# FFN phase: one rotating free list for the up-projection slots, wider weight staging in the down projection, and an issue-order edge in the operand preparation

A Trainium2 kernel in Tile, reviewed for correctness before it was run.

## The reference

~~~python
import jax, jax.numpy as jnp
from jax import lax
import numpy as np
D_MODEL = 1024
BATCH = 1
SEQ = 1024
DEPTH = 1
CHUNK = 64
Q_BLOCK = 128
CONV_DIM = D_MODEL // 2
CONV_WIDTH = 3
N_HEADS = 8
NOPE_DIM = 64
ROPE_DIM = 32
V_DIM = 64
Q_LORA = 384
KV_LORA = 256
ROPE_THETA = 10000.0
D_FF = 2816
PLE_DIM = 256
EPS = 1e-6
QK_DIM = NOPE_DIM + ROPE_DIM
SPLIT_SIZES = (CONV_DIM, CONV_DIM, CONV_DIM, Q_LORA, KV_LORA, ROPE_DIM, D_MODEL, D_MODEL)
N_IN = CONV_DIM * 3 + Q_LORA + KV_LORA + ROPE_DIM + 2 * D_MODEL
kernel_name = "hybrid_conv_mla_gated_stream_block"
def _rmsnorm(x, g):
    xf = x.astype(jnp.float32)
    y = xf * lax.rsqrt(jnp.mean(xf * xf, axis=-1, keepdims=True) + EPS)
    return (y * g.astype(jnp.float32)).astype(x.dtype)
def _causal_dwconv3(x, w):
    s = x.shape[1]
    xp = jnp.pad(x, ((0, 0), (CONV_WIDTH - 1, 0), (0, 0)))
    return xp[:, 0:s] * w[0] + xp[:, 1:s + 1] * w[1] + xp[:, 2:s + 2] * w[2]
def _rope(x, positions):
    half = ROPE_DIM // 2
    inv = 1.0 / (ROPE_THETA ** (jnp.arange(half, dtype=jnp.float32) * (2.0 / ROPE_DIM)))
    ang = positions.astype(jnp.float32)[..., None] * inv
    cos = jnp.cos(ang)[:, :, None, :]
    sin = jnp.sin(ang)[:, :, None, :]
    xf = x.astype(jnp.float32)
    x1, x2 = xf[..., :half], xf[..., half:]
    return jnp.concatenate([x1 * cos - x2 * sin, x2 * cos + x1 * sin], axis=-1).astype(x.dtype)
def _chunk_causal_attention(q, k, v):
    bsz, s, h, dqk = q.shape
    nblk = s // Q_BLOCK
    scale = dqk ** -0.5
    k_chunk = jnp.arange(s) // CHUNK
    qb = q.reshape(bsz, nblk, Q_BLOCK, h, dqk).transpose(1, 0, 2, 3, 4)
    kf = k.astype(jnp.float32)
    vf = v.astype(jnp.float32)
    neg = jnp.finfo(jnp.float32).min
    def one_block(args):
        qi, bi = args
        q_chunk = (bi * Q_BLOCK + jnp.arange(Q_BLOCK)) // CHUNK
        mask = k_chunk[None, :] <= q_chunk[:, None]
        sc = jnp.einsum('bqhd,bkhd->bhqk', qi.astype(jnp.float32), kf) * scale
        sc = jnp.where(mask[None, None], sc, neg)
        pr = jax.nn.softmax(sc, axis=-1)
        return jnp.einsum('bhqk,bkhd->bqhd', pr, vf)
    out = lax.map(one_block, (qb, jnp.arange(nblk)))
    return out.transpose(1, 0, 2, 3, 4).reshape(bsz, s, h, v.shape[-1]).astype(v.dtype)
def setup_inputs(seed: int = 0) -> dict:
    key = jax.random.key(seed)
    ks = jax.random.split(key, 32)
    L = DEPTH
    f32 = jnp.float32
    def w(k, shape, fan_in):
        return jax.random.normal(k, shape, f32) * (fan_in ** -0.5)
    def gain(k, shape):
        return 1.0 + 0.05 * jax.random.normal(k, shape, f32)
    x = jax.random.normal(ks[0], (BATCH, SEQ, D_MODEL), f32)
    p = jax.random.normal(ks[1], (DEPTH, BATCH, SEQ, PLE_DIM), f32)
    offset = jax.random.randint(ks[2], (BATCH, 1), 0, 4096, dtype=jnp.int32)
    positions = offset + jnp.arange(SEQ, dtype=jnp.int32)[None, :]
    return {
        "x": x,
        "p": p,
        "positions": positions,
        "g_mix_pre": gain(ks[3], (L, D_MODEL)),
        "w_in": w(ks[4], (L, D_MODEL, N_IN), D_MODEL),
        "conv_a_w": w(ks[5], (L, CONV_WIDTH, CONV_DIM), CONV_WIDTH),
        "w_a_out": w(ks[6], (L, CONV_DIM, D_MODEL), CONV_DIM),
        "g_q_lat": gain(ks[7], (L, Q_LORA)),
        "w_q_up": w(ks[8], (L, Q_LORA, N_HEADS * QK_DIM), Q_LORA),
        "g_kv_lat": gain(ks[9], (L, KV_LORA)),
        "w_kv_up": w(ks[10], (L, KV_LORA, N_HEADS * (NOPE_DIM + V_DIM)), KV_LORA),
        "w_b_out": w(ks[11], (L, N_HEADS * V_DIM, D_MODEL), N_HEADS * V_DIM),
        "w_o": w(ks[12], (L, D_MODEL, D_MODEL), D_MODEL),
        "g_mix_post": gain(ks[13], (L, D_MODEL)),
        "g_ffn_pre": gain(ks[14], (L, D_MODEL)),
        "w_ffn_up": w(ks[15], (L, D_MODEL, 2 * D_FF), D_MODEL),
        "conv_ffn_w": w(ks[16], (L, CONV_WIDTH, 2 * D_FF), CONV_WIDTH),
        "b_ffn_conv": 0.01 * jax.random.normal(ks[17], (L, 2 * D_FF), f32),
        "w_ffn_down": w(ks[18], (L, D_FF, D_MODEL), D_FF),
        "g_ffn_post": gain(ks[19], (L, D_MODEL)),
        "w_ple_proj": w(ks[20], (L, PLE_DIM, D_MODEL), PLE_DIM),
        "w_ple_gate": w(ks[21], (L, D_MODEL, D_MODEL), D_MODEL),
        "g_ple_post": gain(ks[22], (L, D_MODEL)),
    }
def reference(x, p, positions, g_mix_pre, w_in, conv_a_w, w_a_out, g_q_lat, w_q_up,
              g_kv_lat, w_kv_up, w_b_out, w_o, g_mix_post, g_ffn_pre, w_ffn_up,
              conv_ffn_w, b_ffn_conv, w_ffn_down, g_ffn_post, w_ple_proj, w_ple_gate,
              g_ple_post):
    bsz, s, _ = x.shape
    split_pts = list(np.cumsum(SPLIT_SIZES)[:-1])
    h = x
    for i in range(DEPTH):
        u = _rmsnorm(h, g_mix_pre[i])
        z = u @ w_in[i]
        a_b, a_c, a_x, q_lat, kv_lat, k_rope, gate_a, gate_b = jnp.split(z, split_pts, axis=-1)
        ya = a_b * _causal_dwconv3(a_c * a_x, conv_a_w[i])
        ya = ya @ w_a_out[i]
        q = (_rmsnorm(q_lat, g_q_lat[i]) @ w_q_up[i]).reshape(bsz, s, N_HEADS, QK_DIM)
        kv = (_rmsnorm(kv_lat, g_kv_lat[i]) @ w_kv_up[i]).reshape(bsz, s, N_HEADS, NOPE_DIM + V_DIM)
        q_nope, q_pe = q[..., :NOPE_DIM], q[..., NOPE_DIM:]
        k_nope, v = kv[..., :NOPE_DIM], kv[..., NOPE_DIM:]
        q_pe = _rope(q_pe, positions)
        k_pe = _rope(k_rope[:, :, None, :], positions)
        q_full = jnp.concatenate([q_nope, q_pe], axis=-1)
        k_full = jnp.concatenate(
            [k_nope, jnp.broadcast_to(k_pe, (bsz, s, N_HEADS, ROPE_DIM))], axis=-1)
        ob = _chunk_causal_attention(q_full, k_full, v).reshape(bsz, s, N_HEADS * V_DIM)
        yb = ob @ w_b_out[i]
        mixed = jax.nn.sigmoid(gate_a) * ya + jax.nn.sigmoid(gate_b) * yb
        h = h + _rmsnorm(mixed @ w_o[i], g_mix_post[i])
        u2 = _rmsnorm(h, g_ffn_pre[i])
        up = _causal_dwconv3(u2 @ w_ffn_up[i], conv_ffn_w[i]) + b_ffn_conv[i]
        f_gate, f_val = up[..., :D_FF], up[..., D_FF:]
        f = (jax.nn.gelu(f_gate, approximate=True) * f_val) @ w_ffn_down[i]
        h = h + _rmsnorm(f, g_ffn_post[i])
        e = p[i] @ w_ple_proj[i]
        g = jax.nn.sigmoid(h @ w_ple_gate[i])
        h = h + _rmsnorm(e * g, g_ple_post[i])
    return h
_drawn_inputs = setup_inputs
def setup_inputs(seed=0):
    import zlib
    import numpy as np
    out = dict(_drawn_inputs(seed))
    spreads = {}
    factors = {'g_q_lat': 8.0, 'g_kv_lat': 8.0, 'b_ffn_conv': 7.772}
    for name, (base, spread) in spreads.items():
        noise = np.random.default_rng([zlib.crc32(name.encode()), seed]).standard_normal(out[name].shape)
        drawn = base * np.exp(spread * noise) if base else spread * noise
        out[name] = __import__('jax').numpy.asarray(drawn.astype(out[name].dtype))
    for name, factor in factors.items():
        out[name] = (out[name] * factor).astype(out[name].dtype)
    return out
~~~

## The kernel before

This version passed the check below.

~~~python
import math
from contextlib import ExitStack
import concourse.bass as bass
import concourse.tile as tile
from concourse import bass_utils, mybir
from concourse._compat import with_exitstack
from concourse.masks import make_identity
F32 = mybir.dt.float32
F32R = mybir.dt.float32r
I32 = mybir.dt.int32
AF = mybir.ActivationFunctionType
ALU = mybir.AluOpType
AX = mybir.AxisListType
P = 128
S = 1024
HALF = 512
D = 1024
NH = 8
EPS = 1e-6
SCALE = 96 ** -0.5
NEG = -3.0e38
MAGIC = 12582912.0
NFF = 22
NSLOT = 51
QUADS = (9, 13, 17, 21, 25, 29, 34, 38)
NBLK = 7
INV_2PI_BITS = 0x28BE60DB9391054A
def _turn_parts(n):
    parts = []
    v = INV_2PI_BITS
    top = 62
    for i in range(n):
        lo = top - 12 * (i + 1)
        parts.append(float((v >> lo) & 0xFFF) * 2.0 ** (lo - 64))
    return parts
COL = {}
_n = 0
for _name, _cnt in (
    ("g_mix_pre", 8), ("g_q_lat", 3), ("g_kv_lat", 2), ("g_mix_post", 8), ("g_ffn_pre", 8),
    ("g_ffn_post", 8), ("g_ple_post", 8), ("conv_a", 12), ("conv_f", 132), ("b_f", 44),
    ("inv", 1), ("sign", 1),
):
    COL[_name] = _n
    _n += _cnt
NVEC = _n
class Ring:
    def __init__(self, items):
        self.items = list(items)
        self.n = 0
    def __call__(self):
        self.n += 1
        return self.items[(self.n - 1) % len(self.items)]
    def become(self, items):
        k = self.n % len(self.items)
        old = self.items[k:] + self.items[:k]
        self.items = [i for i in items if i not in old] + [i for i in old if i in items]
        self.n = 0
@with_exitstack
def kernel_body(
    ctx: ExitStack,
    tc: tile.TileContext,
    x: bass.AP,
    p: bass.AP,
    pos: bass.AP,
    vec: bass.AP,
    w_ple: bass.AP,
    w_in: bass.AP,
    w_aout: bass.AP,
    w_q: bass.AP,
    w_k: bass.AP,
    w_v: bass.AP,
    w_bout: bass.AP,
    w_o: bass.AP,
    w_up: bass.AP,
    w_down: bass.AP,
    w_gate: bass.AP,
    out: bass.AP,
):
    nc = tc.nc
    V, G, A = nc.vector, nc.gpsimd, nc.scalar
    cpool = ctx.enter_context(tc.tile_pool(name="const", bufs=1))
    apool = ctx.enter_context(tc.tile_pool(name="slots", bufs=1, reuse_waits="tile"))
    tiny = ctx.enter_context(tc.tile_pool(name="tiny", bufs=4))
    pspool = ctx.enter_context(tc.tile_pool(name="ps", bufs=1, space=bass.MemoryType.PSUM))
    dram = ctx.enter_context(tc.tile_pool(name="dram", bufs=1, space=bass.MemoryType.DRAM))
    psum = pspool.tile([P, 8 * HALF], F32, name="psum")
    held = [(None, None)] * NSLOT
    quad_of = {b + j: (b, j) for b in QUADS for j in range(4)}
    def slot(i, dt):
        b, j = quad_of.get(i, (i, None))
        if held[b][0] != dt:
            n = S if j is None else 4 * S
            held[b] = (dt, apool.tile([P, n], dt, tag=f"s{b}", name=f"s{b}"))
        t = held[b][1]
        return t if j is None else t[:, j * S : (j + 1) * S]
    def several(slots, dt, h):
        b, j = quad_of[slots[0]]
        slot(slots[0], dt)
        v = held[b][1].rearrange("p (k h n) -> p k h n", k=4, h=2)
        return v[:, j : j + len(slots), h, :]
    def f32(i):
        return slot(i, F32)
    def f32r(i):
        return slot(i, F32R)
    def hs(h):
        return slice(h * HALF, (h + 1) * HALF)
    def single(i, h):
        return f32(i)[:, hs(h)]
    def singles(*slots):
        return [(i, h) for i in slots for h in range(2)]
    def parts(i):
        return f32r(i)[:, hs(0)], f32r(i)[:, hs(1)]
    def f(ap):
        return ap.bitcast(F32)
    def bank(i, n=1):
        return psum[:, i * HALF : (i + n) * HALF]
    vecs = cpool.tile([P, NVEC], F32, name="vecs")
    ones = cpool.tile([P, P], F32, name="ones")
    ident = cpool.tile([P, P], F32, name="ident")
    V.memset(ones, 1.0)
    make_identity(nc, ident)
    def col(name, i=0):
        c = COL[name] + i
        return vecs[:, c : c + 1]
    d_e = dram.tile([8, P, S], F32, name="d_e")
    d_l = dram.tile([6, P, S], F32, name="d_l")
    d_yp = dram.tile([4, P, S], F32, name="d_yp")
    d_ya = dram.tile([8, P, S], F32, name="d_ya")
    d_sg = dram.tile([16, P, S], F32, name="d_sg")
    d_h1 = dram.tile([8, P, S], F32, name="d_h1")
    d_z = dram.tile([NFF, P, S], F32, name="d_z")
    d_f = dram.tile([NFF, P, S], F32, name="d_f")
    d_v = dram.tile([NH, P, 8, P], F32, name="d_v")
    d_trig = dram.tile([2, P, P], F32, name="d_trig")
    wblk = Ring(range(NBLK))
    def split(src, hi, lo, eng=None):
        A.copy(hi, src)
        (eng or V).tensor_sub(lo, src, f(hi))
    def block(src, eng=None, dst=None):
        n = src.shape[1]
        hi, lo = parts(wblk() if dst is None else dst)
        split(src, hi[:, :n], lo[:, :n], eng or G)
        return hi, lo
    def wide(src, eng):
        hi, lo = f32r(wblk()), f32r(wblk())
        split(src, hi, lo, eng)
        return [(hi[:, hs(i)], lo[:, hs(i)]) for i in range(2)]
    def load_w(src, raws, cols=1024, dst=(None, None), eng=None):
        raw = f32(raws())
        nc.sync.dma_start(raw[:, :cols], src)
        return [block(raw[:, c : min(c + HALF, cols)], eng, d) for c, d in zip(range(0, cols, HALF), dst)]
    def load_all(w, raws, others):
        where = [None] * NBLK + list(others)
        return [load_w(w[c], raws, dst=where[2 * c : 2 * c + 2]) for c in range(8)]
    def linear(out_ps, w, wc, X, half, cs=None, start=True, stop=True):
        n = len(X)
        cs = cs or slice(0, HALF)
        for a, (pw, px) in enumerate(((0, 0), (1, 0), (0, 1))):
            for k in range(n):
                c = wc + k * P
                nc.tensor.matmul(
                    out_ps,
                    w[c // HALF][pw][:, c % HALF : c % HALF + P],
                    X[k][half][px][:, cs],
                    start=start and a == 0 and k == 0,
                    stop=stop and a == 2 and k == n - 1,
                )
    def rstd(acc, dim, sb, rb, n=HALF):
        nb = n // P
        sums, R = bank(sb)[:, :nb], bank(rb)[:, :n]
        for j in range(nb):
            nc.tensor.matmul(
                sums[:, j : j + 1], acc[:, j * P : (j + 1) * P], ones[:, 0:1], start=True, stop=True
            )
        v, t, r = (tiny.tile([P, 4], F32, tag=f"rs_{x}", name=f"rs_{x}")[:, :nb] for x in "vtr")
        V.tensor_scalar(v, sums, 1.0 / dim, EPS, op0=ALU.mult, op1=ALU.add)
        A.activation(t, v, AF.Sqrt)
        V.reciprocal(r, t)
        V.tensor_mul(t, r, r)
        V.tensor_mul(t, t, v)
        V.tensor_scalar(t, t, -0.5, 1.5, op0=ALU.mult, op1=ALU.add)
        V.tensor_mul(r, r, t)
        for j in range(nb):
            nc.tensor.transpose(R[:, j * P : (j + 1) * P], r[:, j : j + 1].to_broadcast([P, P]), ident)
        return R
    def square_sum(acc, src, accs, sqs):
        n = src.shape[1]
        sq = single(*(accs if acc is None else sqs)())[:, :n]
        A.activation(sq, src, AF.Square)
        if acc is None:
            return sq
        V.tensor_add(acc, acc, sq)
        return acc
    def x_blocks(u, slots):
        names = ("B11", "B21", "B22", "T2", "T3", "T1", "T4")
        where = {n: slots[4 * i : 4 * i + 4] for i, n in enumerate(names)}
        B = {}
        def operand(name, k0, h, n=2):
            B[name] = [parts(i) for i in where[name]]
            if where[name][0] not in quad_of:
                n = 1
            for i in range(0, 4, n):
                if n == 1:
                    split(single(u[k0 + i], h), *B[name][i], V)
                else:
                    to, of = where[name][i : i + n], u[k0 + i : k0 + i + n]
                    split(several(of, F32, h), several(to, F32R, 0), several(to, F32R, 1), V)
        def first():
            operand("B11", 0, 0)
            operand("B21", 4, 0)
        def sub(dst, a, b):
            d, a_, b_ = (several(u[k : k + 4], F32, h) for k, h in (dst, a, b))
            V.tensor_sub(d, a_, b_)
        def second():
            b11, b12, b21, b22 = (0, 0), (0, 1), (4, 0), (4, 1)
            operand("B22", 4, 1)
            sub(b11, b12, b11)
            sub(b12, b22, b12)
            sub(b22, b22, b11)
            operand("T2", 4, 1)
            sub(b21, b21, b22)
        def third():
            operand("T3", 0, 1)
            operand("T1", 0, 0)
            operand("T4", 4, 0)
        return B, first, second, third
    def prod(pt, w, blk):
        for a, (pw, px) in enumerate(((0, 0), (1, 0), (0, 1))):
            for k in range(4):
                nc.tensor.matmul(
                    pt, w[pw][:, k * P : (k + 1) * P], blk[k][px],
                    start=a == 0 and k == 0, stop=a == 2 and k == 3,
                )
    def first_row(src, B, raws, banks, d11, m1, add=False):
        raw = f32(raws())
        nc.sync.dma_start(raw, src)
        w = wide(raw, V)
        b1, b2 = bank(banks()), bank(banks())
        prod(b1, w[0], B["B11"])
        A.copy(m1, b1)
        prod(b2, w[1], B["B21"])
        if add:
            G.tensor_add(d11, d11, m1)
            V.tensor_add(d11, d11, b2)
        else:
            V.tensor_add(d11, b2, m1)
    def pair(src0, src1, B, raws, banks, out0, out1, early=False, hooks=(), add=None):
        r0, r1 = f32(raws()), f32(raws())
        nc.sync.dma_start(r1, src1)
        nc.sync.dma_start(r0, src0)
        d11, d12, d21, d22 = out0[:, hs(0)], out0[:, hs(1)], out1[:, hs(0)], out1[:, hs(1)]
        a11, a12, a21, a22 = r0[:, hs(0)], r0[:, hs(1)], r1[:, hs(0)], r1[:, hs(1)]
        def times(w, name):
            pt = bank(banks())
            prod(pt, w, B[name])
            return pt
        if not early:
            A11, A12 = wide(r0, V)
        A22 = block(a22, G)
        G.tensor_add(a22, a21, a22)
        G.tensor_sub(a21, a11, a21)
        V.tensor_sub(a11, a22, a11)
        V.tensor_sub(a12, a12, a11)
        S2, S4 = wide(r0, V)
        S3, S1 = wide(r1, V)
        m1, u3 = (d12, d21) if add is None else add
        u2 = m1
        if not early:
            A.copy(m1, times(A11, "B11"))
            V.tensor_add(d11, times(A12, "B21"), m1)
        V.tensor_add(u2, times(S2, "T2"), m1)
        V.tensor_add(u3, times(S3, "T3"), u2)
        if add is not None:
            for d, u_ in ((d22, u3), (d21, u3), (d12, u2)):
                G.tensor_add(d, d, u_)
        pt = times(S1, "T1")
        for hook in hooks[:1]:
            hook()
        V.tensor_add(d22, u3 if add is None else d22, pt)
        V.tensor_add(d12, d12, pt)
        V.tensor_add(d21, d21, times(A22, "T4"))
        pt = times(S4, "B22")
        for hook in hooks[1:]:
            hook()
        V.tensor_add(d12, d12, pt)
    raws = Ring([7, 8, 42, 43])
    mm = Ring(range(6))
    SS, RB = 6, 7
    u = [*range(38, 42), *range(34, 38)]
    ps, rw = [f32(raws()) for _ in range(2)], [f32(raws()) for _ in range(2)]
    pX = [[None, None] for _ in range(2)]
    wple = [[None, None] for _ in range(2)]
    def load_p(h):
        for k in range(2):
            nc.sync.dma_start(ps[k][:, hs(h)], p[k * P : (k + 1) * P, hs(h)])
    def load_wple(c, i):
        nc.sync.dma_start(rw[c][:, hs(i)], w_ple[c][:, hs(i)])
    def load_x(h, ks):
        for k in ks:
            nc.sync.dma_start(single(u[k], h), x[k * P : (k + 1) * P, hs(h)])
    def split_p(h):
        for k in range(2):
            pX[k][h] = parts(21 + 2 * h + k)
            split(ps[k][:, hs(h)], *pX[k][h], V)
    load_p(0)
    load_wple(0, 0)
    A.dma_start(vecs, vec)
    load_x(0, range(4))
    load_wple(0, 1)
    load_x(0, range(4, 8))
    load_p(1)
    for i in range(2):
        load_wple(1, i)
    load_x(1, range(8))
    split_p(0)
    for i in range(2):
        wple[0][i] = block(rw[0][:, hs(i)], V if i == 0 else G)
    split_p(1)
    for i in range(2):
        wple[1][i] = block(rw[1][:, hs(i)], G)
    sqs, accs = Ring(singles(44)), Ring(singles(45))
    es = Ring(range(29, 33))
    B, first, second, third = x_blocks(u, [*range(9, 33), *range(38, 42)])
    for h in range(2):
        acc = None
        for k in range(8):
            acc = square_sum(acc, single(u[k], h), accs, sqs)
        R = rstd(acc, D, SS, RB)
        for k in range(8):
            t = single(u[k], h)
            V.scalar_tensor_tensor(t, t, col("g_mix_pre", k), R, op0=ALU.mult, op1=ALU.mult)
        if h == 0:
            first()
        e_ = [f32(es()) for _ in range(4)]
        for hh in range(2):
            for i in range(4):
                pt = bank(mm())
                linear(pt, wple[h], i * 2 * P, pX, hh)
                A.copy(e_[i][:, hs(hh)], pt)
        for i in range(4):
            A.dma_start(d_e[4 * h + i], e_[i])
    wblk.become([*range(NBLK), 33, 50])
    def gate_pair(i, o, o2, early=False, hooks=()):
        pair(w_in[17 + 2 * i], w_in[18 + 2 * i], B, raws, mm, f32(o), f32(o2), early, hooks)
        for j, o_ in enumerate((o, o2)):
            for h in range(2):
                A.activation(single(o_, h), single(o_, h), AF.Sigmoid)
            A.dma_start(d_sg[2 * i + j], f32(o_))
    early, spilled = [47, 48, 45, 49], 2
    NE = len(early) + spilled
    for i in range(NE):
        o = f32(early[(i - NE) % len(early)])
        first_row(w_in[17 + 2 * i], B, raws, mm, o[:, hs(0)], o[:, hs(1)])
        if i < spilled:
            nc.sync.dma_start(d_z[i], o)
    second()
    third()
    others = Ring([44, 46])
    for n, i in enumerate([*range(spilled, NE), *range(spilled)]):
        o = early[n % len(early)]
        if n >= len(early):
            nc.sync.dma_start(f32(o), d_z[i])
        gate_pair(i, o, others(), True)
    def rotary_tables():
        tb = iter(range(11))
        def tt():
            i = next(tb)
            return f32(36 + i // 8)[:, (i % 8) * P : (i % 8 + 1) * P]
        posi = tt().bitcast(I32)
        A.dma_start(posi, pos)
        ang, ahr, al, r1, big, small, y, sn, cs = (tt() for _ in range(9))
        V.tensor_copy(ang, posi)
        V.tensor_scalar_mul(ang, ang, col("inv"))
        ah = tiny.tile([P, P], F32R, name="ah", bufs=1)
        V.tensor_copy(ah, ang)
        V.tensor_copy(ahr, f(ah))
        V.tensor_sub(al, ang, ahr)
        c = _turn_parts(5)
        def frac_of(dst, a, part):
            V.tensor_scalar(r1, a, part, MAGIC, op0=ALU.mult, op1=ALU.add)
            V.tensor_scalar(r1, r1, MAGIC, None, op0=ALU.subtract)
            V.scalar_tensor_tensor(dst, a, part, r1, op0=ALU.mult, op1=ALU.subtract)
        def frac(t_):
            V.tensor_scalar(r1, t_, MAGIC, MAGIC, op0=ALU.add, op1=ALU.subtract)
            V.tensor_sub(t_, t_, r1)
        frac_of(big, ahr, c[0])
        frac(big)
        for a, part in ((ahr, c[1]), (al, c[0])):
            frac_of(y, a, part)
            V.tensor_add(big, big, y)
        frac(big)
        frac_of(small, ahr, c[2])
        frac_of(y, al, c[1])
        V.tensor_add(small, small, y)
        for a, part in ((al, c[2]), (ahr, c[3]), (al, c[3]), (ahr, c[4])):
            V.scalar_tensor_tensor(small, a, part, small, op0=ALU.mult, op1=ALU.add)
        V.tensor_add(big, big, small)
        frac(big)
        V.tensor_scalar(y, big, -1.0, None, op0=ALU.mult)
        V.tensor_max(y, y, big)
        V.tensor_scalar(y, y, -1.0, 0.25, op0=ALU.mult, op1=ALU.add)
        V.tensor_scalar(big, big, 0.49999997, -0.49999997, op0=ALU.min, op1=ALU.max)
        A.activation(sn, big, AF.Sin, scale=2.0 * math.pi)
        A.activation(cs, y, AF.Sin, scale=2.0 * math.pi)
        A.dma_start(d_trig[0], cs)
        A.dma_start(d_trig[1], sn)
    def conv3(dst, src, ws, bias=None):
        w0, w1, w2 = ws
        if bias is None:
            A.activation(dst, src, AF.Copy, scale=w2)
        else:
            A.activation(dst, src, AF.Identity, bias=bias, scale=w2)
        for i, w in ((1, w1), (2, w0)):
            V.scalar_tensor_tensor(dst[:, i:], src[:, : S - i], w, dst[:, i:], op0=ALU.mult, op1=ALU.add)
    for g in range(2):
        ys = [34, 35]
        v, e = f32(47), f32(48)
        for j in range(2):
            ct = 2 * g + j
            pair(w_in[4 + ct], w_in[8 + ct], B, raws, mm, v, e)
            V.tensor_mul(v, v, e)
            conv3(f32(ys[j]), v, [col("conv_a", ct * 3 + i) for i in range(3)])
        if g == 0:
            rotary_tables()
        pair(w_in[2 * g], w_in[2 * g + 1], B, raws, mm, v, e)
        for j, z in ((1, e), (0, v)):
            V.tensor_mul(f32(ys[j]), f32(ys[j]), z)
            A.dma_start(d_yp[2 * g + j], f32(ys[j]))
    outs = Ring([47, 48, 34])
    Rs = {}
    for grp, dim, pairs in (("kv", 256, ((3, 4),)), ("q", 384, ((0, 1), (2, 5)))):
        acc = [None, None]
        for k0, k1 in pairs:
            o = outs(), outs()
            w1 = w_in[12 + k1] if k1 < 5 else w_in[33]
            pair(w_in[12 + k0], w1, B, raws, mm, f32(o[0]), f32(o[1]))
            for k, o_ in zip((k0, k1), o):
                A.dma_start(d_l[k], f32(o_))
                if k < 5:
                    for h in range(2):
                        acc[h] = square_sum(acc[h], single(o_, h), accs, sqs)
        for h in range(2):
            R = rstd(acc[h], dim, SS, RB)
            Rs[grp, h] = single(35 if grp == "kv" else 36, h)
            A.copy(Rs[grp, h], R)
    outs = Ring([47, 48, 34, 44])
    yX = [[None, None] for _ in range(4)]
    w_ao = []
    def mixer_in():
        for k, i in enumerate(range(9, 13)):
            nc.sync.dma_start(f32(i), d_yp[k])
        for k, i in enumerate(range(9, 13)):
            for h in range(2):
                yX[k][h] = parts((25 if h == 0 else 29) + k)
                split(single(i, h), *yX[k][h], V if h else G)
    def mixer_load():
        w_ao.append(load_w(w_aout[len(w_ao)], raws))
    for i in range(NE, 8):
        gate_pair(i, outs(), outs(), hooks=(mixer_in, mixer_load) if i == 7 else ())
    raws = Ring([7, 8])
    wblk.become(range(NBLK))
    lraw = Ring([46, 45, 47])
    lops = Ring([*range(9, 17), 48, 49])
    sas = Ring([40, 41])
    vss = Ring([17, 18])
    lX = [[None, None] for _ in range(5)]
    T = [f32(34), f32(37)]
    qfs, wqs = Ring(singles(45)), Ring([47, 44])
    Qs = Ring([19, 20, 17, 18])
    KE = [[21], [22]]
    KO = [[23, 46], [24]]
    def mixer_out(ft, h):
        pt = bank(mm())
        linear(pt, w_ao[ft // 2], (ft % 2) * 4 * P, yX, h)
        V.tensor_mul(sa[-1][:, hs(h)], sa[-1][:, hs(h)], pt)
        if h:
            A.dma_start(d_ya[ft], sa[-1])
    def latent(k, grp, g, i):
        l = f32(lraw())
        nc.sync.dma_start(l, d_l[k])
        for h in range(2):
            t = l[:, hs(h)]
            V.scalar_tensor_tensor(t, t, col(g, i), Rs[grp, h], op0=ALU.mult, op1=ALU.mult)
            lX[k][h] = parts(lops())
            split(t, *lX[k][h], G)
    def rotary_key():
        trig, kr = f32(38), f32(39)
        for g in range(8):
            src = d_trig[g // 2 % 2].rearrange("(b f) c -> f b c", f=16)
            nc.sync.dma_start(trig[g * 16 : (g + 1) * 16, :].rearrange("f (b c) -> f b c", b=8), src)
        nc.sync.dma_start(kr, d_l[5])
        V.tensor_scalar_mul(trig, trig, col("sign"))
        V.tensor_mul(kr, kr, trig)
        for odd, t in enumerate(T):
            a, z = (0, 64) if odd else (64, 0)
            V.tensor_scalar_mul(t[a : a + 64], trig[a : a + 64], SCALE)
            G.memset(t[z : z + 64], SCALE)
        for a in range(0, P, 64):
            A.copy(trig[a : a + 32], kr[a + 32 : a + 64])
            A.copy(trig[a + 32 : a + 64], kr[a : a + 32])
        G.tensor_add(kr, kr, trig)
        for slots, a in ((KE, 64), (KO, 0)):
            for h in range(2):
                for i in slots[h]:
                    hi, lo = parts(i)
                    split(kr[a : a + 64, hs(h)], hi[a : a + 64], lo[a : a + 64])
    def value(tt_):
        pt = bank(mm())
        h, o = tt_ // 4, (tt_ % 4) * P
        n = 0
        for part, pw in ((0, 0), (0, 1), (1, 0)):
            for k in range(2):
                nc.tensor.matmul(
                    pt, lX[3 + k][h][part][:, o : o + P], wv[k][pw], start=n == 0, stop=n == 5,
                )
                n += 1
        vs = f32r(vss()).rearrange("p (a b d) -> p a b d", b=2, d=P)
        src = pt.rearrange("p (a b d) -> p a b d", b=2, d=64)
        for i, (hi_, lo_) in enumerate(((0, 64), (64, 0))):
            split(src[:, :, i, :], vs[:, :, i, hi_ : hi_ + 64], vs[:, :, i, lo_ : lo_ + 64])
        nc.sync.dma_start(
            d_v[:, :, tt_, :].rearrange("h p d -> p h d"), f(vs.rearrange("p a b d -> p (a b) d"))
        )
    wq = {}
    def query_load(hd):
        if hd < NH:
            raw = single(7, hd % 2)[:, :384]
            nc.sync.dma_start(raw, w_q[hd])
            wq[hd] = [block(raw, None, wqs())]
    def query(hd, h, banks):
        if hd == NH:
            return
        pt = bank(banks())
        linear(pt, wq[hd], 0, lX[0:3], h)
        t = single(*qfs())
        V.tensor_mul(t, pt, T[hd % 2][:, hs(h)])
        q = Qs()
        split(t, *parts(q), G)
        Q[hd, h] = q
    def key(pr, h, banks):
        if pr == NH // 2:
            return
        pt = bank(banks())
        linear(pt, wk, pr * 2 * P, lX[3:5], h)
        for odd, slots in enumerate((KE[h], KO[h])):
            i = slots[pr % len(slots)]
            a = 64 * odd
            hi, lo = parts(i)
            split(pt[a : a + 64], hi[a : a + 64], lo[a : a + 64])
            K[2 * pr + odd, h] = i
    Q, K = {}, {}
    for k in (3, 4):
        latent(k, "kv", "g_kv_lat", k - 3)
    wv = load_w(w_v, raws, dst=(44, 45))
    sa = []
    extra = {
        2: lambda: [latent(k, "q", "g_q_lat", k) for k in range(3)],
        4: rotary_key,
        13: lambda: key(0, 0, mm),
        14: lambda: [query(0, h, mm) for h in range(2)],
    }
    extra.update({5 + t: (lambda t=t: value(t)) for t in range(8)})
    for n in range(16):
        if n % 4 == 0 and n < 12:
            mixer_load()
        if n % 2 == 0:
            sa.append(f32(sas()))
            nc.sync.dma_start(sa[-1], d_sg[n // 2])
        mixer_out(n // 2, n % 2)
        if n == 3:
            wk = load_w(w_k, raws, dst=(50, 33))
        if n == 11:
            query_load(0)
        if n in extra:
            extra[n]()
    oX = [[None, None] for _ in range(4)]
    mX = [[None, None] for _ in range(8)]
    oslots = range(25, 33)
    zt = [parts(42), parts(43)]
    vts = Ring([0, 1])
    prr = Ring([5, 8, 38, 39, 40, 41])
    tts = Ring([4, 2, 3, 6])
    ops = Ring(singles(35) + [(36, 0)])
    obs = Ring([f32(36)[:, HALF + i * 256 : HALF + (i + 1) * 256] for i in range(2)])
    sbk, tpb, pob = Ring(range(4)), Ring([4, 5, 6]), Ring([7])
    for pair_ in zt:
        for t in pair_:
            G.memset(f(t[:, 256:384]), 0.0)
    def scores(hd, b):
        prs = []
        for i in (2 * b, 2 * b + 1):
            n = P * (i + 1)
            if n > HALF and sbk.n % 2:
                sbk()
            st_ = bank(sbk(), 2 if n > HALF else 1)
            if n > HALF:
                sbk()
            h, o = i // 4, (i % 4) * P
            q = parts(Q[hd, h])
            for part_q, part_k in ((0, 0), (0, 1), (1, 0)):
                for kh in range((n + HALF - 1) // HALF):
                    lo_ = kh * HALF
                    w_ = max(min(n - lo_, HALF), 256)
                    nc.tensor.matmul(
                        st_[:, lo_ : lo_ + w_],
                        q[part_q][:, o : o + P],
                        parts(K[hd, kh])[part_k][:, 0:w_],
                        start=part_q == 0 and part_k == 0,
                        stop=part_q == 1,
                    )
            V.memset(st_[0:64, n - 64 : n], NEG)
            nm, sm, ri = (tiny.tile([P, 1], F32, tag=x_, name=x_) for x_ in ("nm", "sm", "ri"))
            V.reduce_max(nm, st_[:, 0:n], axis=AX.X, negate=True)
            pr = f32(prr())
            A.activation(pr[:, 0:n], st_[:, 0:n], AF.Exp, bias=nm, accum_out=sm)
            V.reciprocal(ri, sm)
            (V if n <= 256 else G).tensor_scalar(pr[:, 0:n], pr[:, 0:n], ri, 1.0, op0=ALU.mult, op1=ALU.mult)
            prs.append(pr)
        return prs
    def weighted(hd, b, prs, vt, o):
        po = bank(pob())
        def times_v(kp, th, tl):
            for kk in range(2):
                kt = 2 * kp + kk
                for t_, part in ((th, 0), (tl, 1)):
                    nc.tensor.matmul(
                        po[:, 0:256], vt[:, kt, :], t_[:, kk * 256 : (kk + 1) * 256],
                        start=kt == 0 and part == 0, stop=kt == 2 * b + 1 and part == 1,
                    )
        for kp in range(b + 1):
            pt = bank(tpb())
            for kk in range(2):
                kt = 2 * kp + kk
                for qi in range(2):
                    c0 = (kk * 2 + qi) * P
                    if kt <= 2 * b + qi:
                        nc.tensor.transpose(pt[:, c0 : c0 + P], prs[qi][:, kt * P : (kt + 1) * P], ident)
            if kp == b:
                th, tl = zt[b % 2]
                split(pt[:, 0:256], th[:, 0:256], tl[:, 0:256])
                split(pt[:, 384:512], th[:, 384:512], tl[:, 384:512])
            else:
                th, tl = parts(tts())
                split(pt, th, tl)
            if kp:
                times_v(kp - 1, *z)
            z = th, tl
        times_v(b, *z)
        oh = obs()
        a, z = (64, 0) if hd % 2 else (0, 64)
        A.copy(oh[a : a + 64], po[z : z + 64, 0:256])
        V.tensor_add(o[b // 2][a : a + 64, (b % 2) * 256 : (b % 2 + 1) * 256], po[a : a + 64, 0:256], oh[a : a + 64])
    steps = [(hd, b) for hd in range(NH) for b in range(4)]
    nxt = scores(0, 0)
    for n, (hd, b) in enumerate(steps):
        if b == 0:
            query_load(hd + 1)
            vt = f32r(vts()).rearrange("p (t d) -> p t d", d=P)
            nc.sync.dma_start(f(vt), d_v[hd])
            if hd % 2 == 0:
                key(hd // 2, 1, tpb)
                opair = [single(*ops()) for h in range(2)]
        prs, nxt = nxt, scores(*steps[n + 1]) if n + 1 < len(steps) else None
        if b == 1 and hd % 2:
            key((hd + 1) // 2, 0, tpb)
        if b in (1, 2):
            query(hd + 1, b - 1, tpb)
        weighted(hd, b, prs, vt, opair)
        if b == 3 and hd % 2:
            for h in range(2):
                oX[hd // 2][h] = parts(oslots[hd - 1 + h])
                split(opair[h], *oX[hd // 2][h])
    mm = Ring(range(4))
    mg = Ring(range(42, 51))
    for ft in range(8):
        if ft % 2 == 0:
            w = load_w(w_bout[ft // 2], raws)
        ya, sb = f32(mg()), f32(mg())
        nc.sync.dma_start(ya, d_ya[ft])
        nc.sync.dma_start(sb, d_sg[8 + ft])
        for h in range(2):
            ya_, sb_ = ya[:, hs(h)], sb[:, hs(h)]
            pt = bank(mm())
            linear(pt, w, (ft % 2) * 4 * P, oX, h)
            V.tensor_mul(sb_, sb_, pt)
            V.tensor_add(ya_, ya_, sb_)
            mX[ft][h] = parts(9 + 8 * h + ft)
            split(ya_, *mX[ft][h])
    u = [*range(38, 42), *range(34, 38)]
    wos = load_all(w_o, raws, range(25, 34))
    sqs, accs, sqs2, accs2 = (Ring(singles(i)) for i in (46, 47, 48, 49))
    xrs = Ring(singles(42, 43))
    sbk, rbk = Ring([4, 5, 6]), Ring([7])
    B, first, second, third = x_blocks(u, [*range(9, 33), *range(38, 42)])
    for h in range(2):
        acc = None
        for ft in range(8):
            pt = bank(mm())
            linear(pt, wos[ft], 0, mX, h)
            A.copy(single(u[ft], h), pt)
            acc = square_sum(acc, pt, accs, sqs)
        R = rstd(acc, D, sbk(), rbk())
        acc = None
        for k in range(8):
            xr = single(*xrs())
            nc.sync.dma_start(xr, x[k * P : (k + 1) * P, hs(h)])
            y = single(u[k], h)
            V.scalar_tensor_tensor(y, y, col("g_mix_post", k), R, op0=ALU.mult, op1=ALU.mult)
            (G if k % 2 else V).tensor_add(y, y, xr)
            nc.sync.dma_start(d_h1[k, :, hs(h)], y)
            acc = square_sum(acc, y, accs2, sqs2)
        R = rstd(acc, D, sbk(), rbk())
        for k in range(8):
            y = single(u[k], h)
            V.scalar_tensor_tensor(y, y, col("g_ffn_pre", k), R, op0=ALU.mult, op1=ALU.mult)
        if h == 0:
            first()
        else:
            second()
    wblk.become([*range(NBLK), 45, 50])
    zs, ts_ = [34, 35, 36, 37], Ring([48, 49])
    tps = Ring([4, 6])
    early = [44, 33, 46, 47]
    spilled = 8
    NE = len(early) + spilled
    for j in range(NE):
        z0 = f32(early[(j - NE) % len(early)])
        first_row(w_up[j], B, raws, mm, z0[:, hs(0)], z0[:, hs(1)])
        if j < spilled:
            nc.sync.dma_start(d_z[j], z0)
    third()
    raws = Ring([7, 8, 42, 43])
    mm = Ring(range(4))
    free = [*zs]
    with_, without = [*range(spilled, NE), *range(spilled)], [*range(NE, NFF)]
    order = [j for two in zip(with_, without) for j in two] + with_[len(without):]
    for j in order:
        if j in without:
            z0 = free.pop(0)
        elif j >= spilled:
            z0 = early[j - spilled]
        else:
            z0 = free.pop(0)
            nc.sync.dma_start(f32(z0), d_z[j])
        z1 = free.pop(0)
        free += [z0, z1]
        pair(w_up[j], w_up[NFF + j], B, raws, mm, f32(z0), f32(z1), j < NE)
        cv = []
        for z, ti in ((z0, j), (z1, NFF + j)):
            t = bank(tps(), 2)
            conv3(t, f32(z), [col("conv_f", ti * 3 + i) for i in range(3)], col("b_f", ti))
            cv.append(t)
        fo = f32(ts_())
        A.activation(fo, cv[0], AF.Gelu_apprx_tanh)
        V.tensor_mul(fo, fo, cv[1])
        nc.sync.dma_start(d_f[j], fo)
    mm = Ring(range(6))
    raws = Ring([7, 8])
    wblk.become(range(NBLK))
    yacc = [i for two in zip(free[:4], free[4:]) for i in two]
    extra = [42, 43, 48, 49]
    m1s = [single(*i) for i in singles(45, 50)]
    plans = (
        (range(9, 13), range(13, 17), [21, 25, 29, 38, 17, 0, 9]),
        (range(13, 17), range(21, 25), [25, 38, 17, 0, 9, 29, 13]),
    )
    u3s = singles(24)
    for g, (u0, u1, starts) in enumerate(plans):
        u = [*u0, *u1]
        for k in range(8):
            nc.sync.dma_start(f32(u[k]), d_f[8 * g + k])
        B, first, second, third = x_blocks(u, [i for a in starts for i in (range(a, a + 4) if a else extra)])
        first()
        for i in range(4):
            d11 = single(yacc[2 * i], 0)
            first_row(w_down[8 * g + 2 * i], B, raws, mm, d11, m1s[i] if g else single(yacc[2 * i], 1), bool(g))
        second()
        third()
        for i in range(4):
            w0 = 8 * g + 2 * i
            pair(
                w_down[w0], w_down[w0 + 1], B, raws, mm, f32(yacc[2 * i]), f32(yacc[2 * i + 1]), True,
                add=(m1s[i], single(*u3s[i % 2])) if g else None,
            )
    fops = [[*range(25, 29), 38, 39], [*range(29, 33), 17, 18]]
    fraw = Ring(singles(21, 22, 23))
    fX = [[None, None] for _ in range(6)]
    for h in range(2):
        for k in range(6):
            raw = single(*fraw())
            nc.sync.dma_start(raw, d_f[16 + k, :, hs(h)])
            fX[k][h] = parts(fops[h][k])
            split(raw, *fX[k][h], V if h else G)
    def down(fX, w, h, o):
        pt = bank(mm())
        n = len(fX)
        linear(pt, w, (o % (8 // n)) * n * P, fX, h)
        y = single(yacc[o], h)
        V.tensor_add(y, y, pt)
    fs = ((16, fX[:4]), (20, fX[4:]))
    hrs = Ring(singles(24, 21))
    sqs, sqs2, accs = Ring(singles(48)), Ring(singles(49)), Ring(singles(50))
    hX = [[None, None] for _ in range(8)]
    hslots = range(9, 17), [*range(17, 21), *range(38, 42)]
    SS, RB = 6, 7
    def second_residual(h):
        acc = None
        for k in range(8):
            acc = square_sum(acc, single(yacc[k], h), accs, sqs)
        R = rstd(acc, D, SS, RB)
        for k in range(8):
            hr = single(*hrs())
            nc.sync.dma_start(hr, d_h1[k, :, hs(h)])
            y = single(yacc[k], h)
            V.scalar_tensor_tensor(y, y, col("g_ffn_post", k), R, op0=ALU.mult, op1=ALU.mult)
            (G if k % 2 else V).tensor_add(hr, hr, y)
            hX[k][h] = parts(hslots[h][k])
            split(hr, *hX[k][h], V if k % 2 else G)
    for h in range(2):
        for c, fX_ in fs:
            n = 8 // len(fX_)
            for c_ in range(8 // n):
                w = load_w(w_down[c + c_], raws)
                for o in range(c_ * n, (c_ + 1) * n):
                    down(fX_, w, h, o)
        second_residual(h)
    mm = Ring(range(4))
    sbk, rbk = Ring([4, 5, 6]), Ring([7])
    ers, ors = Ring(singles(22, 23)), Ring(singles(42, 24, 21, 7, 8))
    wgs = load_all(w_gate, raws, [*range(25, 29), 43, *range(29, 33)])
    for h, o, n in ((0, 0, 512), (1, 0, 256), (1, 256, 256)):
        acc = None
        cs = slice(o, o + n)
        base = h * HALF + o
        for ft in range(8):
            er = single(*ers())[:, :n]
            nc.sync.dma_start(er, d_e[ft, :, base : base + n])
            pt = bank(mm())[:, :n]
            linear(pt, wgs[ft], 0, hX, h, cs)
            g_ = single(yacc[ft], h)[:, cs]
            A.activation(g_, pt, AF.Sigmoid)
            V.tensor_mul(g_, g_, er)
            acc = square_sum(acc, g_, accs, sqs2)
        R = rstd(acc, D, sbk(), rbk(), n)
        for k in range(8):
            o_ = single(*ors())[:, :n]
            g_ = single(yacc[k], h)[:, cs]
            hi, lo = hX[k][h]
            G.tensor_add(o_, f(hi[:, cs]), f(lo[:, cs]))
            V.scalar_tensor_tensor(g_, g_, col("g_ple_post", k), R, op0=ALU.mult, op1=ALU.mult)
            (G if k in (0, 2, 4) else V).tensor_add(o_, o_, g_)
            (nc.sync if k % 2 else A).dma_start(out[k * P : (k + 1) * P, base : base + n], o_)
_INV_FREQ_BITS = [
    0x3F800000, 0x3F0FF59A, 0x3EA1E89B, 0x3E361887, 0x3DCCCCCD, 0x3D6655C2, 0x3D0186E3, 0x3C91AD39,
    0x3C23D70A, 0x3BB8449C, 0x3B4F3E38, 0x3AE91528, 0x3A83126F, 0x3A136A16, 0x39A5CB60, 0x393A7753,
]
def _layout(inputs):
    import numpy as np
    a = {k: np.asarray(v) for k, v in inputs.items()}
    def blocks(w, per):
        K, Fo = w.shape
        t = w.reshape(K // P, P, Fo // P // per, per, P).transpose(2, 1, 3, 0, 4)
        return np.ascontiguousarray(t).reshape(Fo // P // per, P, per * K)
    def cols(v):
        return v.reshape(-1, P).T
    def cols3(w):
        return w.reshape(3, -1, P).transpose(2, 1, 0).reshape(P, -1)
    def swapped(w):
        return np.concatenate([w, w[..., 16:], w[..., :16]], axis=-1)
    w_in = a["w_in"][0]
    w_q = a["w_q_up"][0].reshape(384, 8, 96)
    nope, rot = w_q[:, :, :64], swapped(w_q[:, :, 64:])
    w_q = np.concatenate(
        [np.concatenate([(nope, rot), (rot, nope)][i % 2], axis=2)[:, i] for i in range(8)], axis=1
    )
    w_kv = a["w_kv_up"][0].reshape(256, 8, 128)
    down = a["w_ffn_down"][0]
    w_kr = np.tile(swapped(w_in[:, 2176:2208]), 2)
    inv = np.array(_INV_FREQ_BITS, np.uint32).view(np.float32)
    sign = np.array([1.0] * 32 + [-1.0] * 16 + [1.0] * 16, np.float32)
    vec = np.concatenate(
        [
            cols(a["g_mix_pre"][0]), cols(a["g_q_lat"][0]), cols(a["g_kv_lat"][0]), cols(a["g_mix_post"][0]),
            cols(a["g_ffn_pre"][0]), cols(a["g_ffn_post"][0]), cols(a["g_ple_post"][0]),
            cols3(a["conv_a_w"][0]), cols3(a["conv_ffn_w"][0]), cols(a["b_ffn_conv"][0]),
            np.tile(inv, 8)[:, None], np.tile(sign, 2)[:, None],
        ],
        axis=1,
    )
    return {
        "x": a["x"][0].T,
        "p": a["p"][0, 0].T,
        "pos": np.repeat(a["positions"].reshape(8, P), 16, axis=0),
        "vec": vec,
        "w_ple": blocks(a["w_ple_proj"][0], 4),
        "w_in": np.concatenate([blocks(w_in[:, :2176], 1), blocks(w_in[:, 2208:], 1), blocks(w_kr, 1)], axis=0),
        "w_aout": blocks(a["w_a_out"][0], 2),
        "w_q": blocks(w_q, 1),
        "w_k": blocks(w_kv[:, :, :64].reshape(256, 512), 4)[0],
        "w_v": w_kv[:, :, 64:].reshape(2, P, 512).transpose(1, 0, 2).reshape(P, 1024),
        "w_bout": blocks(a["w_b_out"][0], 2),
        "w_o": blocks(a["w_o"][0], 1),
        "w_up": blocks(a["w_ffn_up"][0], 1),
        "w_down": np.concatenate(
            [blocks(down[:1024], 1), blocks(down[1024:2048], 1), blocks(down[2048:2560], 2), blocks(down[2560:], 4)],
            axis=0,
        ),
        "w_gate": blocks(a["w_ple_gate"][0], 1),
    }
_INS = [
    "x", "p", "pos", "vec", "w_ple", "w_in", "w_aout", "w_q", "w_k", "w_v", "w_bout", "w_o",
    "w_up", "w_down", "w_gate",
]
_OUTS = [((1024, 1024), "float32")]
def kernel(**inputs):
    import numpy as _np
    import concourse.bacc as _bacc
    import concourse.tile as _tile
    from concourse import mybir as _mybir
    from concourse.bass_utils import run_bass_kernel_spmd as _run
    inputs = _layout(inputs)
    nc = _bacc.Bacc("TRN2", target_bir_lowering=False, num_devices=1)
    arrays, args = {}, []
    for name in _INS:
        a = _np.ascontiguousarray(inputs[name])
        arrays[f"in_{name}_dram"] = a
        args.append(nc.dram_tensor(f"in_{name}_dram", a.shape, _mybir.dt.from_np(a.dtype), kind="ExternalInput").ap())
    for i, (shape, dtype) in enumerate(_OUTS):
        dt = _mybir.dt.from_np(_np.dtype(dtype))
        args.append(nc.dram_tensor(f"out_{i}_dram", shape, dt, kind="ExternalOutput").ap())
    with _tile.TileContext(nc, schedule_with_timeline_sim=True) as tc:
        kernel_body(tc, *args)
    r = _run(nc, [arrays], core_ids=[0])
    got = r.results[0]["out_0_dram"]
    return _np.ascontiguousarray(got.T).reshape(1, 1024, 1024)
~~~

## The change

The change lets the up-projection's destinations and its gated output share one rotating list of SBUF slots, so that six slots are in circulation from the start and freed ones are reused in order. The visiting order now begins with a block that was not precomputed, and the accumulators and scratch of the down projection are taken from whatever the rotation leaves. The down projection's pairs get four raw-weight buffers instead of two. `tc.issue_after` keeps the Vector work of `third()` behind the last subtraction of `second()`.

~~~diff
--- before.py
+++ after.py
@@ -193,9 +193,9 @@
         return acc
     def x_blocks(u, slots):
         names = ("B11", "B21", "B22", "T2", "T3", "T1", "T4")
         where = {n: slots[4 * i : 4 * i + 4] for i, n in enumerate(names)}
-        B = {}
+        B, t4 = {}, []
         def operand(name, k0, h, n=2):
             B[name] = [parts(i) for i in where[name]]
             if where[name][0] not in quad_of:
                 n = 1
@@ -209,21 +209,22 @@
             operand("B11", 0, 0)
             operand("B21", 4, 0)
         def sub(dst, a, b):
             d, a_, b_ = (several(u[k : k + 4], F32, h) for k, h in (dst, a, b))
-            V.tensor_sub(d, a_, b_)
+            return V.tensor_sub(d, a_, b_)
         def second():
             b11, b12, b21, b22 = (0, 0), (0, 1), (4, 0), (4, 1)
             operand("B22", 4, 1)
             sub(b11, b12, b11)
             sub(b12, b22, b12)
             sub(b22, b22, b11)
             operand("T2", 4, 1)
-            sub(b21, b21, b22)
+            t4.append(sub(b21, b21, b22))
         def third():
-            operand("T3", 0, 1)
-            operand("T1", 0, 0)
-            operand("T4", 4, 0)
+            with tc.issue_after(t4[0].ins):
+                operand("T3", 0, 1)
+                operand("T1", 0, 0)
+                operand("T4", 4, 0)
         return B, first, second, third
     def prod(pt, w, blk):
         for a, (pw, px) in enumerate(((0, 0), (1, 0), (0, 1))):
             for k in range(4):
@@ -717,9 +718,9 @@
             first()
         else:
             second()
     wblk.become([*range(NBLK), 45, 50])
-    zs, ts_ = [34, 35, 36, 37], Ring([48, 49])
+    free = [48, 49, 34, 35, 36, 37]
     tps = Ring([4, 6])
     early = [44, 33, 46, 47]
     spilled = 8
     NE = len(early) + spilled
@@ -730,36 +731,34 @@
             nc.sync.dma_start(d_z[j], z0)
     third()
     raws = Ring([7, 8, 42, 43])
     mm = Ring(range(4))
-    free = [*zs]
     with_, without = [*range(spilled, NE), *range(spilled)], [*range(NE, NFF)]
-    order = [j for two in zip(with_, without) for j in two] + with_[len(without):]
+    order = [j for two in zip(without, with_) for j in two] + with_[len(without):]
     for j in order:
-        if j in without:
-            z0 = free.pop(0)
-        elif j >= spilled:
+        if spilled <= j < NE:
             z0 = early[j - spilled]
         else:
             z0 = free.pop(0)
-            nc.sync.dma_start(f32(z0), d_z[j])
+            if j < NE:
+                nc.sync.dma_start(f32(z0), d_z[j])
         z1 = free.pop(0)
-        free += [z0, z1]
         pair(w_up[j], w_up[NFF + j], B, raws, mm, f32(z0), f32(z1), j < NE)
         cv = []
         for z, ti in ((z0, j), (z1, NFF + j)):
             t = bank(tps(), 2)
             conv3(t, f32(z), [col("conv_f", ti * 3 + i) for i in range(3)], col("b_f", ti))
             cv.append(t)
-        fo = f32(ts_())
+        fo = f32(free[0])
         A.activation(fo, cv[0], AF.Gelu_apprx_tanh)
         V.tensor_mul(fo, fo, cv[1])
         nc.sync.dma_start(d_f[j], fo)
+        free = [*free[1:], z0, z1, free[0]]
     mm = Ring(range(6))
     raws = Ring([7, 8])
     wblk.become(range(NBLK))
-    yacc = [i for two in zip(free[:4], free[4:]) for i in two]
-    extra = [42, 43, 48, 49]
+    yacc = [i for two in zip(free[:4], free[4:8]) for i in two]
+    extra = [42, 43, *free[8:]]
     m1s = [single(*i) for i in singles(45, 50)]
     plans = (
         (range(9, 13), range(13, 17), [21, 25, 29, 38, 17, 0, 9]),
         (range(13, 17), range(21, 25), [25, 38, 17, 0, 9, 29, 13]),
@@ -770,21 +769,23 @@
         for k in range(8):
             nc.sync.dma_start(f32(u[k]), d_f[8 * g + k])
         B, first, second, third = x_blocks(u, [i for a in starts for i in (range(a, a + 4) if a else extra)])
         first()
+        raws = Ring([7, 8])
         for i in range(4):
             d11 = single(yacc[2 * i], 0)
             first_row(w_down[8 * g + 2 * i], B, raws, mm, d11, m1s[i] if g else single(yacc[2 * i], 1), bool(g))
         second()
         third()
+        raws = Ring([7, 8, 22, 23] if g else [7, 8, 45, 50])
         for i in range(4):
             w0 = 8 * g + 2 * i
             pair(
                 w_down[w0], w_down[w0 + 1], B, raws, mm, f32(yacc[2 * i]), f32(yacc[2 * i + 1]), True,
                 add=(m1s[i], single(*u3s[i % 2])) if g else None,
             )
     fops = [[*range(25, 29), 38, 39], [*range(29, 33), 17, 18]]
-    fraw = Ring(singles(21, 22, 23))
+    fraw = Ring(singles(21))
     fX = [[None, None] for _ in range(6)]
     for h in range(2):
         for k in range(6):
             raw = single(*fraw())
@@ -798,9 +799,9 @@
         y = single(yacc[o], h)
         V.tensor_add(y, y, pt)
     fs = ((16, fX[:4]), (20, fX[4:]))
     hrs = Ring(singles(24, 21))
-    sqs, sqs2, accs = Ring(singles(48)), Ring(singles(49)), Ring(singles(50))
+    sqs, sqs2, accs = Ring(singles(extra[2])), Ring(singles(extra[3])), Ring(singles(50))
     hX = [[None, None] for _ in range(8)]
     hslots = range(9, 17), [*range(17, 21), *range(38, 42)]
     SS, RB = 6, 7
     def second_residual(h):
~~~

## The check

The check is the build for the chip, then a run in the instruction-level simulator with its race detector on. The run must end, and the outputs must be finite and agree with the reference within bounds. The ways it can end:

A. it passes
B. a data race: two accesses to the same memory (SBUF, PSUM or DRAM) that nothing orders, a PSUM bank conflict among them
C. a semaphore race: a wait that different increments can meet, or an increment or clear that is not ordered with a wait and can change what the wait sees
D. deadlock or hang: instructions wait on each other for ever, whether the build finds the cycle, the simulator stops, or the run times out
E. NaN or inf turns up in an output or on the way
F. wrong values: finite, but they differ from the reference by more than the check allows
G. a read of memory that was never written or still holds another tile's data, or an access out of bounds
H. the build refuses the kernel: no space, an operand or instruction that the hardware rules do not allow, or a check of the builder such as low-precision accumulation
I. the chip stops the program with an error

## The review, before the run

**Slot model.** `slot()` keeps one tile per tag, together with its dtype. Slots 34–37 share the single tag `s34`, because 34 is in `QUADS`. Asking for any of the four in another dtype runs `held[b] = (dt, apool.tile(...))` and replaces the tile for all four. A set of slots taken from that quad must therefore be uniform in dtype while it is live.

**Rotation.** `free` starts as [48,49,34,35,36,37]. `order` is 12,8,13,9,14,10,15,11,16,0,17,1,…,21,5,6,7, which covers all 22 blocks once. A non-early trip moves the first three entries to the end. An early trip moves two and inserts the early slot before them.
- After 12, 8: [37,48,49,34,44,35,36].
- After 13, 9: [35,36,37,48,49,33,34,44].
- After 14, 10: [33,34,44,35,36,37,46,48,49].
- After 15, 11: [37,46,48,49,33,34,44,47,35,36].
- The 14 trips left rotate by 42, which is 2 modulo 10: [48,49,33,34,44,47,35,36,37,46].

So `yacc` = [48,44,49,47,33,35,34,36] and `extra = [42, 43, *free[8:]]` = [42,43,37,46]. Slots 34, 35 and 36 are F32 accumulators while 37 is an F32R operand slot. In the old version all four quad members fell in `yacc`, and `extra` was the fixed [42,43,48,49].

**Down projection, g = 0.** `starts` puts `extra` at T1.
- `first_row` for i=3 writes both halves of slot 34 in F32 tile A.
- `third()` runs `B[name] = [parts(i) ...]`, and `parts(37)` makes F32R tile B on tag `s34`. Its first write can take the slot once A's accesses end.
- Pair 2 takes `f32(yacc[5])`, slot 35, which makes F32 tile C. Its first write is `V.tensor_add(u3, times(S3, "T3"), u2)` with `u3 = d21`.
- C needs B released. B is still read by the T1 products of pairs 2 and 3.

PSUM closes the cycle. `mm` counts 8 calls in the first rows and 5 per early pair. Pair 2 gets T2, T3, T1, T4, B22 in banks 0,1,2,3,4. Pair 3 gets 5,0,1,2,3. Pair 3's T1 product therefore reuses bank 1, whose reader is pair 2's `u3` add. That add waits for C's slot, C waits for B's release, and B waits for pair 3's T1 product, which waits for the add. No reordering breaks this.

Without that cycle the result would still be lost. Pair 3's `m1 = d12` would be slot 34 in tile C, while the partial product was written in tile A, so it would be an unwritten read. For g = 1, T2 = `extra` repeats the conflict.

**Checked and found safe.**
- `issue_after`: `second()` always precedes `third()`, so `t4[0]` exists. The edges point backward in program order and make no cycle.
- Up loop: `fo = f32(free[0])` differs from `z0` and `z1`, and every use of 34–37 there stays F32. Reuse after T4's reads of `u` is ordinary tracked WAR.
- Early slots: j=8..11 map to `early[0..3]`, matching `(j - NE) % 4`. Spilled blocks reload from `d_z[j]` before use.
- `raws` [7,8,45,50] for g=0: `m1s` is not used until g=1, and the dtype is F32 both times.
- `raws` [7,8,22,23] for g=1: these are `u1` slots, read by `third()` before, same F32 tile. `u3s` uses 24, and `fraw` shrinks to 21 to avoid nothing worse than a wait.
- PSUM in the up loop: `mm` uses 0–3 and `tps` uses 4–7, unchanged.
- The arithmetic of the products is unchanged.

The least trusted place is `extra = [42, 43, *free[8:]]` against the quad 34–37. The slot cycle should be found when the kernel is built.

Chances: A 3, B 1, C 1, D 78, E 4, F 2, G 7, H 4, I 0.

Forecast: D

## The result

The version deadlocked.

~~~text
DeadlockException: Deadlock detected!
Tile s34_8750 (needed by I-8788, InstTensorTensor from kernel.py::273) is waiting for a slot of tag 's34' (without tag= or offset=, a tile's tag is its name) of pool 'slots' (bufs=1); all of that tag's slots are held by s34_8579.
Tile s13_9069 (needed by I-9070, InstTensorCopy from kernel.py::137) is waiting for a slot of tag 's13' (without tag= or offset=, a tile's tag is its name) of pool 'slots' (bufs=1); all of that tag's slots are held by s13_8432.
If the tiles on a line above must be live at the same time, raise bufs= for their tag or give some of them another tag.
  line 932, in kernel: with _tile.TileContext(nc, schedule_with_timeline_sim=True) as tc:
~~~

## The repair

A later version passed the same check. Against the failing version:

~~~diff
--- before.py
+++ after.py
@@ -756,8 +756,10 @@
     mm = Ring(range(6))
     raws = Ring([7, 8])
     wblk.become(range(NBLK))
-    yacc = [i for two in zip(free[:4], free[4:8]) for i in two]
-    extra = [42, 43, *free[8:]]
+    extra = [i for i in free if i not in quad_of][-2:]
+    free = [i for i in free if i not in extra]
+    yacc = [i for two in zip(free[:4], free[4:]) for i in two]
+    extra = [42, 43, *extra]
     m1s = [single(*i) for i in singles(45, 50)]
     plans = (
         (range(9, 13), range(13, 17), [21, 25, 29, 38, 17, 0, 9]),
~~~

## Why

**The lines.** `yacc = [i for two in zip(free[:4], free[4:8]) for i in two]` and `extra = [42, 43, *free[8:]]` split the rotated list by position. After 22 trips `free` is [48,49,33,34,44,47,35,36,37,46]. So `yacc` is [48,44,49,47,33,35,34,36] and `extra` is [42,43,37,46].

Slots 34–37 are one quad with one tag, `s34`. `slot()` keeps one tile per tag and replaces it when the dtype changes. Slots 34, 35 and 36 are asked for as F32, but 37 is asked for as F32R.

**Code order at g = 0.**
- `first_row` for i = 3 uses slot 34 in the old F32 tile.
- `third()` prepares T1 in `extra`. `parts(37)` makes an F32R tile, the holder `s34_8579`.
- Pairs 0 and 1 use no `s34` accumulator.
- Pair 2 asks for `f32(yacc[5])`, slot 35, and makes a new F32 tile, the waiter `s34_8750`.

The numbering agrees if tiles and instructions share one counter.
- After 8579 come tile `s46`, eight T1 split instructions, tile `s9` and four T4 split instructions.
- Two early pairs of 78 instructions follow, so the next number is 8750.
- Pair 2 then issues 37 instructions before its second accumulator add, which is I-8788.
- Counting from the hunk headers, line 273 is `V.tensor_add(u3, times(S3, "T3"), u2)`. Its `u3` is `d21`, in slot 35.

**The cycle.**
- I-8788 needs the slot held by `s34_8579`.
- That tile is released after its last reader, and pair 3's T1 product reads it in block k = 2.
- `mm` gives pair 2 banks 0,1,2,3,4 and pair 3 banks 5,0,1,2,3. Pair 3's T1 product therefore reuses bank 1, which holds pair 2's T3 product.
- Bank 1 is freed only by I-8788.

**The second line of the message.** The same count places tile 9069 and I-9070 at the start of T4 in `third()` for g = 1, where slots 13–16 turn from F32 data to F32R operand. The earlier tile `s13_8432` is still needed there. For example, the T1 split reads it and must overwrite slots 29–32, which pair 3's B22 product of g = 0 reads. That product reuses bank 3, whose reader is another pair 2 add into the stuck tile. This wait is downstream. The version before the change already had the same T4 slots and passed.

**The repair.** `extra = [i for i in free if i not in quad_of][-2:]` picks [47,46], which have tags of their own. `free = [i for i in free if i not in extra]` leaves all of 34–37 among the accumulators. With the `yacc` line, that gives [48,44,49,35,33,36,34,37]. The last line only rebuilds the four-entry list. The quad is again all F32, so no second `s34` tile is made between the first rows and the pairs. That removes the cause and does not merely silence the check.

`issue_after`, the new visiting order, the shared rotation and the wider `raws` are unchanged by the repair and passed, so none of them alone is the fault.

**Not settled.** The message does not name every later tile of the tag: the `s34` tile that T2 asks for at g = 1 is absent. Whether g = 1 would deadlock on its own was not run.

## On a chip

The build stops, so no program reaches a chip. By the code the conflict lies in tile bookkeeping: slots 34–37 are disjoint column ranges of one quad (`t[:, j * S : (j + 1) * S]`), so the accumulators and operand slot 37 do not share bytes if successive `s34` tiles take the same place. What a chip would do with such a program was not run.

## The review in hindsight

The forecast was right and named the mechanism. The deciding step was tracing `free` through the whole `order` to `extra` = [42,43,37,46], then setting that against the rule that one tag holds one dtype at a time. The bank count closed the cycle: pair 3's T1 product on bank 1, behind pair 2's `u3` add. The instruction in the message is that very add.

One sentence goes too far: "Without that cycle the result would still be lost." Tile B is written only in the columns of slot 37. With one buffer for the tag, the partial product in slot 34's columns would probably still be there in bytes. What follows from the code is a read through a tile that had not written those columns. The review says this in its next sentence, and a checker could refuse it. Neither outcome was run.

The review did not foresee the `s13` line, but that wait is a consequence of the first.

## What to carry to other kernels

When several logical slots share one allocation and the allocator keys it by dtype, check that every group handed out together from it has one dtype while it is live. When a fixed slot list becomes the remainder of a rotation, run the rotation to its last trip with real numbers and see which slots each consumer gets. For a suspected slot deadlock, follow the holder's last reader and ask what that reader needs; here a PSUM bank in a ring led back to the waiter.
